# A change to a kernel

A Trainium2 kernel in Tile for eight cores. Each change is traced through the code before it is run; then its result is given, and at the end why.

## The inputs

From the reference program:

~~~python
D_MODEL = 1024
BATCH = 1
SEQ = 512
DEPTH = 1
N_HEADS = 8
HEAD_DIM = 64
N_KV_HEADS = 2
GQA_REP = N_HEADS // N_KV_HEADS
D_ATTN = N_HEADS * HEAD_DIM
D_KV = N_KV_HEADS * HEAD_DIM
D_CONV = D_MODEL - D_ATTN
N_CONV_GROUPS = 8
CONV_K = 3
D_MIX = D_ATTN + D_CONV
CMP_BLOCK = 32
CMP_STRIDE = 16
CMP_HIDDEN = 2 * HEAD_DIM
SEL_BLOCK = 64
N_SEL = 16
WINDOW = 512
Q_BLOCK = 128
N_BUCKETS = 32
MAX_DISTANCE = 128
EPS = 1e-6
NEG = -1e30
FORCE_SCORE = 1e3
IN_SPLITS = (D_ATTN, 6 * D_KV, 3 * N_HEADS, D_ATTN, D_CONV, D_CONV, D_CONV, D_CONV)
IN_COLS = sum(IN_SPLITS)
kernel_name = "hymba_nsa_shortconv_hybrid"
_drawn_inputs = setup_float32
def setup_float32(seed: int = 0) -> dict:
    key = jax.random.key(0)
    ks = jax.random.split(key, 16)
    f32 = jnp.float32
    nrm = lambda k, shape, scale: jax.random.normal(k, shape, f32) * scale
    return {
        "x": nrm(ks[0], (BATCH, SEQ, D_MODEL), 1.0),
        "norm_w": 1.0 + nrm(ks[1], (DEPTH, D_MODEL), 0.01),
        "w_in": nrm(ks[2], (DEPTH, D_MODEL, IN_COLS), D_MODEL ** -0.5),
        "w_ck1": nrm(ks[3], (DEPTH, CMP_BLOCK, HEAD_DIM, CMP_HIDDEN), (CMP_BLOCK * HEAD_DIM) ** -0.5),
        "w_ck2": nrm(ks[4], (DEPTH, CMP_HIDDEN, HEAD_DIM), CMP_HIDDEN ** -0.5),
        "pe_k": nrm(ks[5], (DEPTH, CMP_BLOCK, HEAD_DIM), 0.02),
        "w_cv1": nrm(ks[6], (DEPTH, CMP_BLOCK, HEAD_DIM, CMP_HIDDEN), (CMP_BLOCK * HEAD_DIM) ** -0.5),
        "w_cv2": nrm(ks[7], (DEPTH, CMP_HIDDEN, HEAD_DIM), CMP_HIDDEN ** -0.5),
        "pe_v": nrm(ks[8], (DEPTH, CMP_BLOCK, HEAD_DIM), 0.02),
        "conv_w": nrm(ks[9], (DEPTH, CONV_K, D_CONV), CONV_K ** -0.5),
        "w_out": nrm(ks[10], (DEPTH, D_MIX, D_MODEL), D_MIX ** -0.5),
        "rel_bias": nrm(ks[11], (N_BUCKETS, N_HEADS), 0.5),
        "final_norm_w": 1.0 + nrm(ks[12], (D_MODEL,), 0.01),
    }
def setup_float32(seed=0):
    import zlib
    import numpy as np
    out = dict(_drawn_inputs(seed))
    spreads = {}
    factors = {'norm_w': 6.722,
     'w_ck1': 21.088,
     'w_ck2': 19.969,
     'pe_k': 64.0,
     'pe_v': 64.0,
     'final_norm_w': 33.346,
     'w_cv1': 6.286,
     'w_cv2': 4.923,
     'rel_bias': 8.0}
    for name, (base, spread) in spreads.items():
        noise = np.random.default_rng([zlib.crc32(name.encode()), seed]).standard_normal(out[name].shape)
        drawn = base * np.exp(spread * noise) if base else spread * noise
        out[name] = __import__('jax').numpy.asarray(drawn.astype(out[name].dtype))
    for name, factor in factors.items():
        out[name] = (out[name] * factor).astype(out[name].dtype)
    return out
def setup_inputs():
    return {k: jnp.asarray(v).astype(jnp.bfloat16) for k, v in setup_float32(0).items()}
~~~

## The kernel

This version passes the check below.

~~~python
import math
import ml_dtypes
import numpy as np
import concourse.bass as bass
from concourse import mybir
from concourse.masks import make_identity
from concourse.replica_groups import get_dma_mask_from_physical, logical_to_physical_core_id
BF = mybir.dt.bfloat16
F32 = mybir.dt.float32
AF = mybir.ActivationFunctionType
ALU = mybir.AluOpType
AX = mybir.AxisListType
GROUPS = [list(range(8))]
NEG = -1e30
EPS = 1e-6
def input_shard_spec():
    eight = ("core_a", "core_b", "hbm")
    four = ("core_b", "hbm")
    return {
        "w_ck1": (None, four, None, None),
        "w_cv1": (None, four, None, None),
        "pe_k": (None, four, None),
        "pe_v": (None, four, None),
        "conv_w": (None, None, eight),
        "rel_bias": (None, eight),
    }
def _bucket(n):
    n = np.maximum(n, 0)
    nf = np.maximum(n, 1).astype(np.float32)
    large = 16 + (np.log(nf / np.float32(16)) / np.float32(math.log(8.0)) * np.float32(16)).astype(np.int32)
    return np.where(n < 16, n, np.minimum(large, 31))
def _onehot():
    dist = np.arange(1024) - 512
    onehot = np.zeros((33, 1024), np.float32)
    b = _bucket(dist)
    for i, d in enumerate(dist):
        if d < 0:
            onehot[32, i] = NEG
        else:
            onehot[b[i], i] = 1.0
    return onehot
def _popcount(m):
    return bin(m).count("1")
class _InOrder:
    def __init__(self, tc, engine, dmas):
        self._tc, self._engine, self._last, self._head, self._dmas = tc, engine, None, None, dmas
    def partition_id(self):
        block = self._tc.nc.cur_bb.bb
        n = len(block.instructions)
        pid = self._engine.partition_id()
        for i in block.instructions[n:]:
            if self._last is not None:
                self._tc.add_manual_dep(i, self._last.ins.name,
                                        mybir.DependencyInfo(mybir.DependencyClass.NoSync, mybir.DependencyReason.DATA),
                                        reason="program order")
            self._head = i.name
        self._last = None
        return pid
    def __getattr__(self, name):
        call = getattr(self._engine, name)
        def issue(*args, **kwargs):
            inst = call(*args, **kwargs)
            before = [self._last.ins.name if self._last is not None else self._head]
            if name == "dma_start" and self._dmas:
                before.append(self._dmas[-1].ins.name)
            for b in before:
                if b is not None:
                    self._tc.add_manual_dep(inst.ins, b,
                                            mybir.DependencyInfo(mybir.DependencyClass.NoSync, mybir.DependencyReason.DATA),
                                            reason="program order")
            self._last = inst
            if name == "dma_start":
                self._dmas.append(inst)
            return inst
        return issue
def kernel(tc, ins, outs):
    nc = tc.nc
    bf = ml_dtypes.bfloat16
    quad_np = (np.arange(128)[:, None] % 32 == np.arange(128)[None, :] % 32).astype(np.float32)
    d_onehot = nc.inline_tensor(_onehot().astype(bf), name="onehot_c")
    d_quad = nc.inline_tensor(quad_np, name="quad_c")
    d_vec = nc.dram_tensor("vec_scratch", [1024], BF, kind="Internal")
    x = ins["x"][0]
    w_in = ins["w_in"][0].rearrange("(k p) c -> p k c", p=128)
    out = outs[0][0]
    dmas = []
    pe, ve, ac, sp = (_InOrder(tc, e, dmas) for e in (nc.tensor, nc.vector, nc.scalar, nc.sync))
    gp = nc.gpsimd
    gq = _InOrder(tc, nc.gpsimd, [])
    pid_a = nc.scalar.partition_id()
    pid_s = nc.sync.partition_id()
    def after(inst, other):
        tc.add_manual_dep(inst.ins, other.ins.name,
                          mybir.DependencyInfo(mybir.DependencyClass.Sync, mybir.DependencyReason.DATA), reason="load order")
    with tc.sbuf_pool(name="sb", bufs=1) as sb, tc.psum_pool(name="ps", bufs=1) as pp:
        def psum(dt=F32):
            return pp.tile([128, 512] if dt == F32 else [128, 1024], dt, tag="b", name="pb", bufs=6)
        def psum_long():
            return pp.tile([128, 512], F32, tag="l", name="pl", bufs=2)
        def S(shape, dt, name):
            return sb.tile(shape, dt, name=name)
        ident = S([128, 128], BF, "ident")
        flip = S([128, 128], BF, "flip")
        oneh = S([33, 1024], BF, "oneh")
        rbt = S([33, 1], BF, "rbt")
        one = S([128, 4], F32, "one")
        warm = S([128, 512], BF, "warm")
        land = [S([128, 8, 256], BF, f"land{h}") for h in range(2)]
        ve.memset(one[:], 1.0)
        epst = S([128, 1], F32, "epst")
        ve.memset(epst[:], EPS)
        ve.memset(warm[:], 0.0)
        pid_v = ve.partition_id()
        gp.memset(rbt[32:33, :], 1.0)
        make_identity(nc, ident[:])
        gp.memset(flip[:], 0.0)
        gp.affine_select(out=flip[:], in_=flip[:], compare_op=ALU.not_equal, fill=1.0, base=-127, pattern=[[1, 128]], channel_multiplier=1)
        for h in range(2):
            ve.memset(land[h][:], 0.0)
        xt = [S([128, 1024], BF, f"x{n}") for n in range(4)]
        nwr = S([8, 128], BF, "nwr")
        wA = S([128, 8, 128], BF, "wA")
        wB = S([128, 8, 128], BF, "wB")
        wC = S([128, 8, 4, 64], BF, "wC")
        wZ = S([128, 8, 88], BF, "wZ")
        grp_a, grp_s = pid_a // 4, pid_s // 4
        def load_x(n):
            sp.dma_start(out=xt[n][:], in_=x[n * 128:(n + 1) * 128, :])
        def load_wc(s):
            dst = wC[:, :, s, :] if s < 4 else wZ[:, :, 0:64]
            return sp.dma_start(out=dst, in_=w_in[:, :, bass.ds(pid_s * 64 + (1816 + 512 * s if s < 4 else 1304), 64)])
        load_x(0)
        sp.dma_start(out=nwr[:], in_=ins["norm_w"][0].rearrange("(k p) -> k p", p=128))
        load_x(1)
        ac.dma_start(out=wB[:, :, 64:128], in_=w_in[:, :, bass.ds((pid_a % 4) * 128 + grp_a * 64 + 768, 64)])
        sp.dma_start(out=oneh[:], in_=d_onehot[:])
        sp.dma_start(out=rbt[0:32, :], in_=ins["rel_bias"][:])
        ac.dma_start(out=wB[:, :, 0:64], in_=w_in[:, :, bass.ds(grp_a * 64 + 640, 64)])
        load_x(2)
        load_x(3)
        ac.activation(one[:, 1:2], one[:, 0:1], AF.Sqrt)
        sp.dma_start(out=wA[:, :, 0:64], in_=w_in[:, :, bass.ds(pid_s * 64, 64)])
        sp.dma_start(out=wA[:, :, 64:128], in_=w_in[:, :, bass.ds(grp_s * 64 + 512, 64)])
        w1 = S([128, 8, 128], BF, "w1")
        per = S([8, 2, 64], BF, "per")
        w2 = S([128, 2, 64], BF, "w2")
        cwr = S([3, 64], BF, "cwr")
        def keep_warm(n):
            pw = psum()
            for _ in range(n):
                pe.matmul(pw[:], lhsT=warm[:, 0:128], rhs=warm[:], start=True, stop=True)
        keep_warm(6)
        nw = S([128, 8], F32, "nw")
        wAh = S([128, 8, 128], BF, "wAh")
        wAl = S([128, 8, 128], BF, "wAl")
        wBh = S([128, 8, 128], BF, "wBh")
        xT = S([128, 8, 512], BF, "xT")
        ss = S([128, 4], F32, "ss")
        junk = S([128, 1024], BF, "junk")
        p2 = psum_long()
        p1 = psum_long()
        def nw_bc(k0, k1, w):
            return nw[:, k0:k1].unsqueeze(2).to_broadcast([128, k1 - k0, w])
        def transposes(n):
            px = psum(BF)
            for k in range(8):
                pe.transpose(px[:, k * 128:(k + 1) * 128], xt[n][:, k * 128:(k + 1) * 128], ident[:])
            ve.tensor_copy(xT[:, :, n * 128:(n + 1) * 128], px[:].rearrange("p (k t) -> p k t", k=8))
            ac.activation(junk[:], xt[n][:], AF.Square, accum_out=ss[:, n:n + 1])
        def t2(n):
            for k in range(8):
                pe.matmul(p2[:, n * 128:(n + 1) * 128], lhsT=wBh[:, k, :], rhs=xT[:, k, n * 128:(n + 1) * 128], start=(k == 0), stop=(k == 7))
        transposes(0)
        pn = psum(BF)
        pe.transpose(pn[:, 0:8], nwr[:], ident[0:8, 0:8])
        ve.tensor_copy(nw[:], pn[:, 0:8])
        transposes(1)
        pv = psum()
        for c in range(8):
            pe.matmul(pv[:, c:c + 1], lhsT=oneh[:, c * 128:(c + 1) * 128], rhs=rbt[:], start=True, stop=True)
        keep_warm(2)
        vec = S([128, 8], BF, "vec")
        ve.tensor_copy(vec[:], pv[:, 0:8])
        ve.tensor_tensor(wBh[:, :, 64:128], wB[:, :, 64:128], nw_bc(0, 8, 64), op=ALU.mult)
        gp.tensor_tensor(wBh[:, :, 0:64], wB[:, :, 0:64], nw_bc(0, 8, 64), op=ALU.mult)
        sp.dma_start(out=d_vec[:].rearrange("(c p) -> p c", p=128), in_=vec[:])
        DT = S([128, 512], BF, "DT")
        qlb = S([95, 512], BF, "qlb")
        kb = S([95, 31], BF, "kb")
        sp.dma_start(out=w1[64:128, :, :], in_=ins["w_ck1"][0].rearrange("j d h -> d j h"))
        sp.dma_start(out=w1[0:64, :, :], in_=ins["w_cv1"][0].rearrange("j d h -> d j h"))
        sp.dma_start(out=per[:, 0, :], in_=ins["pe_v"][0])
        sp.dma_start(out=per[:, 1, :], in_=ins["pe_k"][0])
        sp.dma_start(out=cwr[:], in_=ins["conv_w"][0])
        sp.dma_start(out=DT[:], in_=bass.AP(tensor=d_vec, offset=385, ap=[[1, 128], [1, 512]]))
        load_wc(4)
        sp.dma_start(out=wZ[:, :, 64:88], in_=w_in[:, :, 1280:1304])
        sp.dma_start(out=qlb[64:95, :], in_=bass.AP(tensor=d_vec, offset=1, ap=[[16, 31], [1, 512]]))
        transposes(2)
        t2(0)
        transposes(3)
        t2(1)
        t2(2)
        t2(3)
        ms = S([128, 4], F32, "ms")
        sd = S([128, 4], F32, "sd")
        rstd = S([128, 4], F32, "rstd")
        rh = S([128, 2, 4], BF, "rh")
        ve.tensor_scalar(ms[:], ss[:], 1.0 / 1024, EPS, op0=ALU.mult, op1=ALU.add)
        ac.activation(sd[:], ms[:], AF.Sqrt)
        ve.tensor_tensor(wAh[:, 0:4, :], wA[:, 0:4, :], nw_bc(0, 4, 128), op=ALU.mult)
        ve.reciprocal(rstd[:], sd[:])
        ve.tensor_copy(rh[:, 0, :], rstd[:])
        ve.tensor_tensor(rh[:, 1, :], rstd[:], rh[:, 0, :], op=ALU.subtract)
        wAf = S([128, 8, 128], F32, "wAf")
        for c in (slice(0, 4), slice(4, 8)):
            gp.tensor_tensor(wAf[:, c, :], wA[:, c, :], nw_bc(c.start, c.stop, 128), op=ALU.mult)
        kvs = S([128, 512], BF, "kvs")
        kT = S([128, 512], BF, "kT")
        vT = S([128, 512], BF, "vT")
        kv_copy = ac.activation(kvs[64:128, :], p2[64:128, :], AF.Copy)
        for k in range(4, 8):
            ac.activation(wAh[:, k, :], wA[:, k, :], AF.Copy, scale=nw[:, k:k + 1])
        with tc.collective(replica_groups=GROUPS, shared_outs=[kT[:], vT[:]], sems=1, stream="kv") as cc:
            for arm in tc.SwitchCoreId([mybir.EngineType.Pool]):
                r = arm.logical % 8
                base = arm.logical - r
                g4 = base + (r // 4) * 4
                q4 = r % 4
                inc = 0
                dst = (kT if q4 % 2 == 0 else vT)[(q4 // 2) * 64:(q4 // 2) * 64 + 64, :]
                for o in range(4):
                    tgt = logical_to_physical_core_id(g4 + o, arm.node_id_4)
                    mask = get_dma_mask_from_physical(arm.pa.phys, tgt)
                    inc += _popcount(get_dma_mask_from_physical(tgt, arm.pa.phys))
                    cc.remote_dma(dst, kvs[64:128, :], remote_sem=cc.sems[0], pid=tgt % 8, routing_id=arm.pa.rid, dma_engine_mask=mask)
                cc.wait_inc(cc.sems[0], inc, acquire=[kT[:], vT[:]])
        after(load_wc(3), kv_copy)
        load_wc(0)
        load_wc(2)
        load_wc(1)
        sp.dma_start(out=w2[:, 0, :], in_=ins["w_ck2"][0])
        sp.dma_start(out=w2[:, 1, :], in_=ins["w_cv2"][0])
        for c in (slice(0, 4), slice(4, 8)):
            gp.tensor_tensor(wAl[:, c, :], wAf[:, c, :], wAh[:, c, :], op=ALU.subtract)
        for k in range(4):
            pe.matmul(p1[:], lhsT=wAh[:, k, :], rhs=xT[:, k, :], start=(k == 0), stop=False)
        pr = psum()
        for n in range(4):
            for v in range(2):
                pe.matmul(pr[:, n * 128:(n + 1) * 128], lhsT=rh[:, v, n:n + 1].to_broadcast([128, 128]), rhs=ident[:],
                          start=(v == 0), stop=(v == 1))
        for k in range(4, 8):
            pe.matmul(p1[:], lhsT=wAh[:, k, :], rhs=xT[:, k, :], start=False, stop=False)
        rbc = S([128, 512], F32, "rbc")
        ac.activation(rbc[:], pr[:], AF.Copy)
        ac.activation(one[:, 2:3], sd[:, 0:1], AF.Tanh)
        pbb = psum()
        for dl in range(4):
            pe.matmul(pbb[:, (3 - dl) * 128:(4 - dl) * 128], lhsT=DT[:, dl * 128:(dl + 1) * 128], rhs=flip[:], start=True, stop=True)
        BB = S([128, 512], F32, "BB")
        ac.activation(BB[:], pbb[:], AF.Copy)
        ppe = psum(BF)
        pe.transpose(ppe[:, 0:8], per[:].rearrange("j s d -> j (s d)"), ident[0:8, 0:8])
        pcw = psum(BF)
        for hf in range(2):
            pe.transpose(pcw[hf * 64:hf * 64 + 64, 0:3], cwr[:], ident[0:3, 0:3])
        segv = S([64, 8, 32], BF, "segv")
        segk = S([128, 2, 8, 32], BF, "segk")
        gp.memset(segk[64:128, 1], 0.0)
        gp.tensor_copy(kb[64:95, :], flip[0:31, 97:128])
        half = (pid_v % 4) // 2
        odd = (pid_v % 2) * 8
        def windows(t):
            return t[:].rearrange("p (a b) -> p a b", b=16)[:, bass.ds(half, 31), bass.ds(odd, 8)]
        xn = S([128, 8, 512], BF, "xn")
        for k in range(8):
            ve.tensor_scalar(xn[:, k, :], xT[:, k, :], nw[:, k:k + 1], None, op0=ALU.mult)
        rv, p1v, p2v = windows(rbc), windows(p1), windows(p2)
        sg = S([128, 8, 31], F32, "sg")
        qf = S([64, 512], F32, "qf")
        qh = S([128, 512], BF, "qh")
        def q_half(h):
            c = slice(h * 256, h * 256 + 256)
            ve.scalar_tensor_tensor(qh[0:64, c], p1[0:64, c], 0.125, rbc[0:64, c], op0=ALU.mult, op1=ALU.mult)
            ac.activation(qh[64:128, c], qh[0:64, c], AF.Copy)
        ve.tensor_tensor(segv[:, :, 0:31].rearrange("p j c -> p c j"), p2v[0:64], rv[0:64], op=ALU.mult)
        ve.tensor_copy(segk[64:128, 0, :, 31], ppe[64:128, 0:8])
        ve.tensor_copy(segv[:, :, 31], ppe[0:64, 0:8])
        cw = S([128, 3], F32, "cw")
        ve.tensor_scalar(cw[:], pcw[:, 0:3], 0.5, None, op0=ALU.mult)
        dg = S([128, 3, 128], BF, "dg")
        rst = S([128, 256], F32, "rst")
        rst2 = S([128, 256], F32, "rst2")
        ve.tensor_copy(rst[0:64, :], rbc[0:64, 0:256])
        ve.tensor_copy(rst[64:128, :], rbc[64:128, 256:512])
        for j in range(3):
            ve.tensor_scalar(dg[:, j, :], ident[:], cw[:, j:j + 1], None, op0=ALU.mult)
        ks = S([128, 512], BF, "ks")
        vs = S([128, 512], BF, "vs")
        for hf in range(2):
            c = slice(hf * 256, hf * 256 + 256)
            ve.tensor_tensor(ks[:, c], kT[:, c], rbc[:, c], op=ALU.mult)
        for hf in range(2):
            c = slice(hf * 256, hf * 256 + 256)
            gp.tensor_tensor(vs[:, c], vT[:, c], rbc[:, c], op=ALU.mult)
        gp.tensor_tensor(rst2[:], rst[:], rst[:], op=ALU.mult)
        for k in range(8):
            pe.matmul(p1[:], lhsT=wAl[:, k, :], rhs=xT[:, k, :], start=False, stop=(k == 7))
        pq = [None] * 5
        def conv_mm(s, k0=0, k1=8):
            if k0 == 0:
                pq[s] = psum()
            for k in range(k0, k1):
                for hf in range(2):
                    pe.matmul(pq[s][hf * 64:hf * 64 + 64, 0:256], lhsT=wC[:, k, s, :] if s < 4 else wZ[:, k, 0:64], rhs=xn[:, k, hf * 256:(hf + 1) * 256],
                              start=(k == 0), stop=(k == 7))
        mn = S([128, 8], F32, "mn")
        va = S([128, 4, 2, 64], BF, "va")
        den = S([128, 4, 3], F32, "den")
        rc = S([128, 4, 3], F32, "rc")
        cf = S([128, 4, 3], F32, "cf")
        tg = S([128, 4, 3], F32, "tg")
        po = [None, None]
        att = [dict() for _ in range(8)]
        def qk(a):
            i, s = a // 2, a % 2
            nk = (i + 1) * 128
            sl = slice(s * 64, s * 64 + 64)
            att[a]["S"] = psum()
            pe.matmul(att[a]["S"][:, 0:nk], lhsT=qh[sl, i * 128:(i + 1) * 128], rhs=ks[sl, 0:nk], start=True, stop=True)
        def soft_max(a):
            nk = (a // 2 + 1) * 128
            att[a]["N"] = S([128, nk], F32, f"ng{a}")
            ve.tensor_tensor_reduce(att[a]["N"][:], att[a]["S"][:, 0:nk], BB[:, 512 - nk:512], -1.0, 3e38, ALU.add, ALU.min, mn[:, a:a + 1])
        def soft_exp(a):
            i, s = a // 2, a % 2
            att[a]["P"] = S([128, (i + 1) * 128], BF, f"P{a}")
            ac.activation(att[a]["P"][:], att[a]["N"][:], AF.Exp, bias=mn[:, a:a + 1], scale=-1.0, accum_out=den[:, i, s + 1:s + 2])
        def soft(a):
            soft_max(a)
            soft_exp(a)
        def w_rc(i):
            ve.reciprocal(rc[:, i, 1:3], den[:, i, 1:3])
        def w_cf(i):
            ve.scalar_tensor_tensor(cf[:, i, 1:3], tg[:, i, 1:3], 1.0, rc[:, i, 1:3], op0=ALU.add, op1=ALU.mult)
        def w_rows(a):
            i, s = a // 2, a % 2
            att[a]["W"] = S([128, (i + 1) * 128], BF, f"W{a}")
            ve.tensor_scalar(att[a]["W"][:], att[a]["P"][:], cf[:, i, s + 1:s + 2], None, op0=ALU.mult)
        def ptr(a):
            att[a]["T"] = psum(BF)
            for j in range(a // 2 + 1):
                pe.transpose(att[a]["T"][:, j * 128:(j + 1) * 128], att[a]["W"][:, j * 128:(j + 1) * 128], ident[:])
        def evac(a):
            nk = (a // 2 + 1) * 128
            att[a]["PT"] = S([128, nk], BF, f"PT{a}")
            if a == 6:
                ve.tensor_copy(att[a]["PT"][:], att[a]["T"][:, 0:nk])
            else:
                ac.activation(att[a]["PT"][:], att[a]["T"][:, 0:nk], AF.Copy)
        def pvm(a):
            i, s = a // 2, a % 2
            h = i // 2
            if a % 4 == 0:
                po[h] = psum_long()
            for j in range(i + 1):
                pe.matmul(po[h][h * 64:h * 64 + 64, (i % 2) * 128:(i % 2) * 128 + 128], lhsT=va[:, j, s, :], rhs=att[a]["PT"][:, j * 128:(j + 1) * 128],
                          start=(a % 4 == 0 and j == 0), stop=False, tile_position=(0, h * 64))
        u = S([128, 258], BF, "u")
        vc = S([128, 64], BF, "vc")
        pcT = S([128, 512], BF, "pcT")
        gq.memset(vc[:], 0.0)
        gq.memset(pcT[:], 0.0)
        gp.memset(u[0:64, 0:2], 0.0)
        hp = S([128, 62], F32, "hp")
        hall = S([128, 4, 62], F32, "hall")
        zs = S([128, 256], F32, "zs")
        g3 = S([128, 4, 3, 1], F32, "g3")
        tz = S([128, 256], F32, "tz")
        zz = S([128, 256], F32, "zz")
        p1s = S([64, 512], F32, "p1s")
        ve.tensor_tensor(sg[64:128].rearrange("p j c -> p c j"), p1v[64:128], rv[64:128], op=ALU.mult)
        q_half(0)
        ac.activation(p1s[:], p1[0:64, :], AF.Copy, scale=0.125)
        gq.tensor_tensor(qf[:, 0:256], p1s[:, 0:256], rbc[0:64, 0:256], op=ALU.mult)
        ve.tensor_copy(segk[64:128, 0, :, 0:31], sg[64:128])
        pg = psum()
        for n in range(4):
            for k in range(8):
                pe.matmul(pg[:, n * 24:(n + 1) * 24], lhsT=xn[:, k, n * 128:(n + 1) * 128], rhs=wZ[:, k, 64:88], start=(k == 0), stop=(k == 7))
        ve.tensor_tensor(segk[64:128, 1, :, 0:31], sg[64:128], segk[64:128, 0, :, 0:31], op=ALU.subtract)
        ve.tensor_tensor(g3[:], pg[:, 0:96].rearrange("p (n b h) -> p n b h", n=4, h=8)[:, :, :, bass.ds(pid_v, 1)],
                         rstd[:].unsqueeze(2).unsqueeze(3).to_broadcast([128, 4, 3, 1]), op=ALU.mult)
        ac.activation(tg[:], g3[:].rearrange("p n b o -> p n (b o)"), AF.Tanh, scale=0.5)
        qk(0)
        qk(1)
        soft(0)
        phv = psum()
        for j in range(8):
            pe.matmul(phv[:, 0:32], lhsT=w1[0:64, j, :], rhs=segv[:, j, :], start=(j == 0), stop=(j == 7))
        ve.tensor_scalar(hp[:, 31:62], phv[:, 0:31], phv[:, 31:32], None, op0=ALU.add)
        ph = psum()
        for v in range(2):
            for j in range(8):
                pe.matmul(ph[:, 0:32], lhsT=w1[64:128, j, :], rhs=segk[64:128, v, j, :], start=(v == 0 and j == 0), stop=(v == 1 and j == 7))
        qk(2)
        hp_last = ve.tensor_scalar(hp[:, 0:31], ph[:, 0:31], ph[:, 31:32], None, op0=ALU.add)
        soft(1)
        conv_mm(4)
        with tc.collective(replica_groups=GROUPS, shared_outs=[hall[:]], sems=1, stream="hid") as cc:
            for arm in tc.SwitchCoreId([mybir.EngineType.Pool]):
                r = arm.logical % 8
                base = arm.logical - r
                g4 = base + (r // 4) * 4
                inc = 0
                for o in range(4):
                    tgt = logical_to_physical_core_id(g4 + o, arm.node_id_4)
                    mask = get_dma_mask_from_physical(arm.pa.phys, tgt)
                    inc += _popcount(get_dma_mask_from_physical(tgt, arm.pa.phys))
                    cc.remote_dma(hall[:, r % 4, :], hp[:], remote_sem=cc.sems[0], pid=tgt % 8, routing_id=arm.pa.rid, dma_engine_mask=mask)
                cc.wait_inc(cc.sems[0], inc, acquire=[hall[:]])
        wo = S([128, 8, 1024], BF, "wo")
        wo_src = ins["w_out"][0].rearrange("(b r p) c -> b p r c", b=2, p=64)
        for q in range(4):
            for hf in range(2):
                d = sp.dma_start(out=wo[hf * 64:hf * 64 + 64, 2 * q:2 * q + 2, :], in_=wo_src[hf][:, 2 * q:2 * q + 2, :])
                if q == 0 and hf == 0:
                    after(d, hp_last)
        quad = S([128, 128], F32, "quad")
        sp.dma_start(out=quad[:], in_=d_quad[:])
        fwb = S([128, 256], BF, "fwb")
        xres = S([128, 2, 256], BF, "xres")
        for g in range(4):
            sp.dma_start(out=fwb[g * 32:g * 32 + 32, :],
                         in_=ins["final_norm_w"][g * 256:(g + 1) * 256].unsqueeze(0).to_broadcast([32, 256]))
        for g in range(4):
            sp.dma_start(out=xres[g * 32:g * 32 + 32, :, :],
                         in_=x.rearrange("(h r) c -> r h c", h=2)[bass.ds(pid_s * 32, 32), :, g * 256:(g + 1) * 256])
        def conv_evac(s, name):
            t = S([128, 256], F32, name)
            ac.activation(t[:], pq[s][:, 0:256], AF.Copy)
            return t
        q_half(1)
        qk(3)
        soft(2)
        after(gq.tensor_tensor(qf[:, 256:512], p1s[:, 256:512], rbc[0:64, 256:512], op=ALU.mult), hp_last)
        gq.tensor_tensor(qlb[0:64, :], qf[:], qh[0:64, :], op=ALU.subtract)
        qk(4)
        zr = conv_evac(4, "zr")
        gq.tensor_tensor(zs[:], zr[:], rst[:], op=ALU.mult)
        pvt = psum(BF)
        for n in range(4):
            pe.transpose(pvt[:, n * 128:(n + 1) * 128], vs[:, n * 128:(n + 1) * 128], ident[:])
        soft(3)
        conv_mm(3)
        w_rc(0)
        w_cf(0)
        w_rows(0)
        cz = S([128, 256], F32, "cz")
        m1 = S([128, 256], F32, "m1")
        tcz = S([128, 256], F32, "tcz")
        conv_mm(0)
        hs = S([128, 2, 31], F32, "hs")
        ht = S([128, 2, 31], F32, "ht")
        h2 = S([128, 2, 31], F32, "h2")
        hh = S([128, 2, 31], BF, "hh")
        hl = S([128, 2, 31], BF, "hl")
        ve.reduce_sum(hs[:].rearrange("p s c -> p (s c)"), hall[:].rearrange("p s c -> p c s"), axis=AX.X)
        ac.activation(va[:], pvt[:, 0:512].rearrange("p (n s d) -> p n s d", n=4, s=2), AF.Copy)
        ac.activation(ht[:], hs[:], AF.Tanh, scale=0.5)
        soft_max(4)
        w_rows(1)
        ve.scalar_tensor_tensor(h2[:], ht[:], 1.0, hs[:], op0=ALU.add, op1=ALU.mult)
        w_rc(1)
        ve.tensor_copy(hh[:], h2[:])
        w_cf(1)
        ve.tensor_tensor(hl[:], h2[:], hh[:], op=ALU.subtract)
        w_rows(2)
        w_rows(3)
        czr = conv_evac(3, "czr")
        gq.tensor_tensor(cz[:], czr[:], rst[:], op=ALU.mult)
        gq.tensor_tensor(m1[:], czr[:], rst2[:], op=ALU.mult)
        soft_exp(4)
        pk = psum()
        for v, src in enumerate((hh, hl)):
            pe.matmul(pk[0:64, 0:31], lhsT=w2[:, 0, :], rhs=src[:, 0, :], start=(v == 0), stop=(v == 1))
        for v, src in enumerate((hh, hl)):
            pe.matmul(pk[0:31, 64:128], lhsT=src[:, 1, :], rhs=w2[:, 1, :], start=(v == 0), stop=(v == 1))
        qk(5)
        qk(6)
        ptr(0)
        ptr(1)
        khl = S([128, 31], BF, "khl")
        ve.tensor_scalar(kb[0:64, :], pk[0:64, 0:31], 0.5, None, op0=ALU.mult)
        ac.activation(vc[0:31, :], pk[0:31, 64:128], AF.Copy, scale=0.5)
        ve.scalar_tensor_tensor(khl[64:128, :], pk[0:64, 0:31], 0.5, kb[0:64, :], op0=ALU.mult, op1=ALU.subtract)
        ve.tensor_copy(khl[0:64, :], kb[0:64, :])
        ac.activation(tz[:], zs[:], AF.Tanh, scale=0.5)
        gq.tensor_tensor(zz[:], tz[:], zs[:], op=ALU.mult)
        gq.tensor_tensor(zz[:], zz[:], zs[:], op=ALU.add)
        soft(5)
        evac(0)
        evac(1)
        hS = conv_evac(0, "hS")
        hS2 = S([128, 256], F32, "hS2")
        gq.tensor_tensor(hS2[:], hS[:], rst2[:], op=ALU.mult)
        wz = S([128, 256], F32, "wz")
        wzb = S([128, 256], F32, "wzb")
        pc = psum()
        for i in range(4):
            isl = slice(i * 128, (i + 1) * 128)
            o = pc[:, i * 32:i * 32 + 31]
            pe.matmul(o, lhsT=qlb[:, isl], rhs=kb[:], start=True, stop=False)
            pe.matmul(o, lhsT=qh[:, isl], rhs=khl[:], start=False, stop=True)
        soft(6)
        ptr(2)
        ptr(3)
        qk(7)
        conv_mm(2)
        conv_mm(1)
        pcv = pc[:, 0:128].rearrange("p (n c) -> p n c", n=4)[:, :, 0:31]
        mc = S([128, 4], F32, "mc")
        sc = S([128, 4, 31], F32, "sc")
        pcx = S([128, 4, 31], F32, "pcx")
        pcw_ = S([128, 4, 31], BF, "pcw_")
        ve.tensor_reduce(mc[:], pcv, axis=AX.X, op=ALU.max)
        w_rc(2)
        ve.tensor_scalar(mc[:], mc[:], -1e25, None, op0=ALU.max)
        w_cf(2)
        ve.tensor_tensor(sc[:], pcv, mc[:].unsqueeze(2).to_broadcast([128, 4, 31]), op=ALU.subtract)
        ac.activation(pcx[:], sc[:], AF.Exp)
        evac(2)
        ac.activation(tcz[:], cz[:], AF.Tanh, scale=0.5)
        soft(7)
        evac(3)
        ve.reduce_sum(den[:, :, 0], pcx[:], axis=AX.X)
        w_rows(4)
        ve.tensor_scalar(den[:, :, 0], den[:, :, 0], 1e-30, None, op0=ALU.max)
        w_rows(5)
        ve.reciprocal(rc[:, :, 0], den[:, :, 0])
        ve.tensor_tensor(u[:, 2:258], pq[2][:, 0:256], hS2[:], op=ALU.mult)
        ve.scalar_tensor_tensor(cf[:, :, 0], tg[:, :, 0], 1.0, rc[:, :, 0], op0=ALU.add, op1=ALU.mult)
        ve.tensor_copy(u[64:128, 0:2], u[0:64, 256:258])
        ve.tensor_tensor(pcw_[:], pcx[:], cf[:, :, 0:1].to_broadcast([128, 4, 31]), op=ALU.mult)
        pvm(0)
        pvm(1)
        pvm(2)
        pvm(3)
        py = psum()
        for j in range(3):
            pe.matmul(py[:, 0:256], lhsT=dg[:, j, :], rhs=u[:, j:j + 256], start=(j == 0), stop=(j == 2))
        pct = psum(BF)
        for i in range(4):
            pe.transpose(pct[0:31, i * 128:(i + 1) * 128], pcw_[:, i, :], ident[:])
        ac.activation(pcT[0:31, :], pct[0:31, 0:512], AF.Copy)
        ve.scalar_tensor_tensor(wz[:], tcz[:], 1.0, m1[:], op0=ALU.add, op1=ALU.mult)
        w_rc(3)
        ve.tensor_tensor(wzb[:], pq[1][:, 0:256], wz[:], op=ALU.mult)
        w_cf(3)
        def pvc(i):
            h = i // 2
            pe.matmul(po[h][h * 64:h * 64 + 64, (i % 2) * 128:(i % 2) * 128 + 128], lhsT=vc[:], rhs=pcT[:, i * 128:(i + 1) * 128],
                      start=False, stop=(i % 2 == 1), tile_position=(0, h * 64))
        w_rows(6)
        w_rows(7)
        ptr(4)
        ptr(5)
        pvc(0)
        pvc(1)
        ptr(6)
        ptr(7)
        evac(4)
        evac(5)
        evac(7)
        res = [S([128, 256], BF, f"res{h}") for h in range(2)]
        fs, fd, fr = ([S([128, 1], F32, f"{n}{h}") for h in range(2)] for n in ("fs", "fd", "fr"))
        pf = [None, None]
        def open_project(h):
            pf[h] = psum()
            pe.matmul(pf[h][:, 0:256], lhsT=ident[:], rhs=xres[:, h, :], start=True, stop=False)
        def project(h, r0=0, r1=8):
            for r in range(r0, r1):
                for g in range(4):
                    pe.matmul(pf[h][g * 32:g * 32 + 32, 0:256], lhsT=mall[h][:, r, :], rhs=wo[:, r, g * 256:(g + 1) * 256], start=False, stop=(r == 7),
                              tile_position=(0, g * 32))
        def row_sum(h):
            sq = S([128, 256], F32, f"sq{h}")
            ac.activation(sq[:], pf[h][:, 0:256], AF.Square, accum_out=fs[h][:])
            pq2 = psum()
            pe.matmul(pq2[:, 0:1], lhsT=quad[:], rhs=fs[h][:], start=True, stop=True)
            ac.activation(fd[h][:], pq2[:, 0:1], AF.Sqrt, scale=1.0 / 1024, bias=epst[:, 0:1])
        def norm_out(h):
            ve.reciprocal(fr[h][:], fd[h][:])
            ve.scalar_tensor_tensor(res[h][:], pf[h][:, 0:256], fr[h][:], fwb[:], op0=ALU.mult, op1=ALU.mult)
        mix = [S([128, 256], BF, f"mix{h}") for h in range(2)]
        mall = [S([128, 8, 32], BF, f"mall{h}") for h in range(2)]
        def attn_half(h):
            hsl = slice(h * 64, h * 64 + 64)
            ve.scalar_tensor_tensor(mix[h][0:64, :], po[h][hsl, 0:256], 0.25, zz[hsl, :], op0=ALU.mult, op1=ALU.mult)
        def conv_half(h):
            hsl = slice(h * 64, h * 64 + 64)
            ve.tensor_tensor(mix[h][64:128, :], py[hsl, 0:256], wzb[hsl, :], op=ALU.mult)
        def exchange(h):
            with tc.collective(replica_groups=GROUPS, shared_outs=[mall[h][:]], sems=1, stream=f"a2a{h}") as cc:
                inc = cc.remote_dma_broadcast_einops(mall[h][:], mix[h][:].rearrange("p (s f) -> p s f", s=8), remote_sem=cc.sems[0], rearrange="R p S f -> S p R f")
                cc.wait_inc(cc.sems[0], inc, acquire=[mall[h][:]])
        conv_half(0)
        attn_half(0)
        exchange(0)
        evac(6)
        open_project(0)
        pvm(4)
        pvm(5)
        pvm(6)
        pvm(7)
        pvc(2)
        pvc(3)
        conv_half(1)
        attn_half(1)
        exchange(1)
        open_project(1)
        def gather():
            with tc.collective(replica_groups=GROUPS, shared_outs=[land[0][:], land[1][:]], sems=4, stream="out") as cc:
                for arm in tc.SwitchCoreId([mybir.EngineType.Pool]):
                    r = arm.logical % 8
                    base = arm.logical - r
                    p0 = logical_to_physical_core_id(base, arm.node_id_4)
                    mask = get_dma_mask_from_physical(arm.pa.phys, p0)
                    inc = sum(_popcount(get_dma_mask_from_physical(logical_to_physical_core_id(base + o, arm.node_id_4), p0)) for o in range(8))
                    pieces = [(h, c) for h in range(2) for c in range(2)]
                    for h, c in pieces:
                        cc.remote_dma(land[h][c * 64:c * 64 + 64, r, :], res[h][c * 64:c * 64 + 64, :], remote_sem=cc.sems[2 * h + c], pid=p0 % 8, routing_id=arm.pa.rid, dma_engine_mask=mask)
                    if r == 0:
                        for h, c in pieces:
                            cc.wait_inc(cc.sems[2 * h + c], inc, acquire=[land[h][c * 64:c * 64 + 64, :, :]])
        def store(h):
            for g in range(4):
                eng = sp if g % 2 == 0 else ac
                eng.dma_start(out=out[h * 256:(h + 1) * 256, g * 256:(g + 1) * 256].rearrange("(r p) f -> p r f", p=32), in_=land[h][g * 32:g * 32 + 32, :, :])
        ac.activation(one[:, 3:4], one[:, 0:1], AF.Sqrt)
        project(0)
        project(1, 0, 5)
        row_sum(0)
        project(1, 5, 8)
        norm_out(0)
        row_sum(1)
        norm_out(1)
        gather()
        store(0)
        store(1)
~~~

## The check

Each version is built for the chip and then run in the instruction-level simulator with its race detector on. The run must end, and the outputs must be finite and agree with the reference within bounds. A version can fail by a data race, a semaphore race, a deadlock, NaN or inf, wrong values, a read of memory that it has not written, or a refusal by the build. The simulator fills memory that was never written with NaN and refuses most reads of bytes that still belong to an earlier tile. Tile gives a tile its slot at its first write; tiles of one tag take their slots in the order in which the code first writes them, while other ready work may be reordered; a deadlock over slots is found when the kernel is built. The race detector takes semaphore waits and drains, with what follows from them, as order. Queue order serves between TensorE's matmuls and transposes, except in the row-tile case below; on another engine it does not order a compute instruction's write after an earlier compute instruction's read, whatever the distance. It also counts as data races, when nothing orders them, two engines on one PSUM bank and 32-partition quadrant, reads included; two matmuls from different row tiles of one tiling mode into one bank and quadrant; and two Pool instructions in which different Q7 cores both read or both write the same 16 partitions, the cores being counted from each operand's start partition. A wait on an engine's compute instruction covers its earlier compute instructions. Most reads of SBUF or PSUM bytes last written under another tensor's name are refused, padding included.

## Change 1, to the kernel above

~~~diff
--- before.py
+++ after.py
@@ -327,12 +327,12 @@
             i, s = a // 2, a % 2
             nk = (i + 1) * 128
             sl = slice(s * 64, s * 64 + 64)
-            att[a]["S"] = psum()
-            pe.matmul(att[a]["S"][:, 0:nk], lhsT=qh[sl, i * 128:(i + 1) * 128], rhs=ks[sl, 0:nk], start=True, stop=True)
+            att[a]["S"] = psum()[:, 0:nk]
+            pe.matmul(att[a]["S"], lhsT=qh[sl, i * 128:(i + 1) * 128], rhs=ks[sl, 0:nk], start=True, stop=True)
         def soft_max(a):
             nk = (a // 2 + 1) * 128
             att[a]["N"] = S([128, nk], F32, f"ng{a}")
-            ve.tensor_tensor_reduce(att[a]["N"][:], att[a]["S"][:, 0:nk], BB[:, 512 - nk:512], -1.0, 3e38, ALU.add, ALU.min, mn[:, a:a + 1])
+            ve.tensor_tensor_reduce(att[a]["N"][:], att[a]["S"], BB[:, 512 - nk:512], -1.0, 3e38, ALU.add, ALU.min, mn[:, a:a + 1])
         def soft_exp(a):
             i, s = a // 2, a % 2
             att[a]["P"] = S([128, (i + 1) * 128], BF, f"P{a}")
@@ -348,17 +348,30 @@
             i, s = a // 2, a % 2
             att[a]["W"] = S([128, (i + 1) * 128], BF, f"W{a}")
             ve.tensor_scalar(att[a]["W"][:], att[a]["P"][:], cf[:, i, s + 1:s + 2], None, op0=ALU.mult)
-        def ptr(a):
+        def ptr(i):
+            nk = (i + 1) * 128
+            T = psum(BF)
+            for s in range(2):
+                for j in range(i + 1):
+                    pe.transpose(T[:, s * nk + j * 128:s * nk + (j + 1) * 128], att[2 * i + s]["W"][:, j * 128:(j + 1) * 128], ident[:])
+            att[2 * i]["T"] = T
+        def ptr_one(a):
             att[a]["T"] = psum(BF)
             for j in range(a // 2 + 1):
                 pe.transpose(att[a]["T"][:, j * 128:(j + 1) * 128], att[a]["W"][:, j * 128:(j + 1) * 128], ident[:])
-        def evac(a):
+        def evac(i):
+            nk = (i + 1) * 128
+            t = S([128, 2 * nk], BF, f"PT{i}")
+            ac.activation(t[:], att[2 * i]["T"][:, 0:2 * nk], AF.Copy)
+            att[2 * i]["PT"], att[2 * i + 1]["PT"] = t[:, 0:nk], t[:, nk:2 * nk]
+        def evac_one(a):
             nk = (a // 2 + 1) * 128
-            att[a]["PT"] = S([128, nk], BF, f"PT{a}")
-            if a == 6:
-                ve.tensor_copy(att[a]["PT"][:], att[a]["T"][:, 0:nk])
+            t = S([128, nk], BF, f"PTa{a}")
+            if a % 2 == 0:
+                ve.tensor_copy(t[:], att[a]["T"][:, 0:nk])
             else:
-                ac.activation(att[a]["PT"][:], att[a]["T"][:, 0:nk], AF.Copy)
+                ac.activation(t[:], att[a]["T"][:, 0:nk], AF.Copy)
+            att[a]["PT"] = t[:]
         def pvm(a):
             i, s = a // 2, a % 2
             h = i // 2
@@ -482,6 +495,12 @@
         gq.tensor_tensor(cz[:], czr[:], rst[:], op=ALU.mult)
         gq.tensor_tensor(m1[:], czr[:], rst2[:], op=ALU.mult)
         soft_exp(4)
+        hS = conv_evac(0, "hS")
+        hS2 = S([128, 256], F32, "hS2")
+        gq.tensor_tensor(hS2[:], hS[:], rst2[:], op=ALU.mult)
+        ac.activation(tz[:], zs[:], AF.Tanh, scale=0.5)
+        gq.tensor_tensor(zz[:], tz[:], zs[:], op=ALU.mult)
+        gq.tensor_tensor(zz[:], zz[:], zs[:], op=ALU.add)
         pk = psum()
         for v, src in enumerate((hh, hl)):
             pe.matmul(pk[0:64, 0:31], lhsT=w2[:, 0, :], rhs=src[:, 0, :], start=(v == 0), stop=(v == 1))
@@ -490,23 +509,16 @@
         qk(5)
         qk(6)
         ptr(0)
-        ptr(1)
         khl = S([128, 31], BF, "khl")
         ve.tensor_scalar(kb[0:64, :], pk[0:64, 0:31], 0.5, None, op0=ALU.mult)
-        ac.activation(vc[0:31, :], pk[0:31, 64:128], AF.Copy, scale=0.5)
         ve.scalar_tensor_tensor(khl[64:128, :], pk[0:64, 0:31], 0.5, kb[0:64, :], op0=ALU.mult, op1=ALU.subtract)
         ve.tensor_copy(khl[0:64, :], kb[0:64, :])
-        ac.activation(tz[:], zs[:], AF.Tanh, scale=0.5)
-        gq.tensor_tensor(zz[:], tz[:], zs[:], op=ALU.mult)
-        gq.tensor_tensor(zz[:], zz[:], zs[:], op=ALU.add)
+        ac.activation(vc[0:31, :], pk[0:31, 64:128], AF.Copy, scale=0.5)
+        evac(0)
         soft(5)
-        evac(0)
-        evac(1)
-        hS = conv_evac(0, "hS")
-        hS2 = S([128, 256], F32, "hS2")
-        gq.tensor_tensor(hS2[:], hS[:], rst2[:], op=ALU.mult)
         wz = S([128, 256], F32, "wz")
         wzb = S([128, 256], F32, "wzb")
+        ptr(1)
         pc = psum()
         for i in range(4):
             isl = slice(i * 128, (i + 1) * 128)
@@ -514,8 +526,6 @@
             pe.matmul(o, lhsT=qlb[:, isl], rhs=kb[:], start=True, stop=False)
             pe.matmul(o, lhsT=qh[:, isl], rhs=khl[:], start=False, stop=True)
         soft(6)
-        ptr(2)
-        ptr(3)
         qk(7)
         conv_mm(2)
         conv_mm(1)
@@ -530,26 +540,22 @@
         w_cf(2)
         ve.tensor_tensor(sc[:], pcv, mc[:].unsqueeze(2).to_broadcast([128, 4, 31]), op=ALU.subtract)
         ac.activation(pcx[:], sc[:], AF.Exp)
-        evac(2)
+        evac(1)
         ac.activation(tcz[:], cz[:], AF.Tanh, scale=0.5)
         soft(7)
-        evac(3)
         ve.reduce_sum(den[:, :, 0], pcx[:], axis=AX.X)
         w_rows(4)
         ve.tensor_scalar(den[:, :, 0], den[:, :, 0], 1e-30, None, op0=ALU.max)
         w_rows(5)
         ve.reciprocal(rc[:, :, 0], den[:, :, 0])
+        ve.scalar_tensor_tensor(cf[:, :, 0], tg[:, :, 0], 1.0, rc[:, :, 0], op0=ALU.add, op1=ALU.mult)
+        ve.tensor_tensor(pcw_[:], pcx[:], cf[:, :, 0:1].to_broadcast([128, 4, 31]), op=ALU.mult)
         ve.tensor_tensor(u[:, 2:258], pq[2][:, 0:256], hS2[:], op=ALU.mult)
-        ve.scalar_tensor_tensor(cf[:, :, 0], tg[:, :, 0], 1.0, rc[:, :, 0], op0=ALU.add, op1=ALU.mult)
         ve.tensor_copy(u[64:128, 0:2], u[0:64, 256:258])
-        ve.tensor_tensor(pcw_[:], pcx[:], cf[:, :, 0:1].to_broadcast([128, 4, 31]), op=ALU.mult)
         pvm(0)
         pvm(1)
         pvm(2)
         pvm(3)
-        py = psum()
-        for j in range(3):
-            pe.matmul(py[:, 0:256], lhsT=dg[:, j, :], rhs=u[:, j:j + 256], start=(j == 0), stop=(j == 2))
         pct = psum(BF)
         for i in range(4):
             pe.transpose(pct[0:31, i * 128:(i + 1) * 128], pcw_[:, i, :], ident[:])
@@ -564,15 +570,16 @@
                       start=False, stop=(i % 2 == 1), tile_position=(0, h * 64))
         w_rows(6)
         w_rows(7)
-        ptr(4)
-        ptr(5)
+        ptr(2)
+        py = psum()
+        for j in range(3):
+            pe.matmul(py[:, 0:256], lhsT=dg[:, j, :], rhs=u[:, j:j + 256], start=(j == 0), stop=(j == 2))
         pvc(0)
         pvc(1)
-        ptr(6)
-        ptr(7)
-        evac(4)
-        evac(5)
-        evac(7)
+        ptr_one(6)
+        ptr_one(7)
+        evac(2)
+        evac_one(7)
         res = [S([128, 256], BF, f"res{h}") for h in range(2)]
         fs, fd, fr = ([S([128, 1], F32, f"{n}{h}") for h in range(2)] for n in ("fs", "fd", "fr"))
         pf = [None, None]
@@ -608,7 +615,7 @@
         conv_half(0)
         attn_half(0)
         exchange(0)
-        evac(6)
+        evac_one(6)
         open_project(0)
         pvm(4)
         pvm(5)
~~~

### Trace

Step 1. The hunks, in order.
- `qk`/`soft_max`: `att[a]["S"]` becomes a sliced view of a tag "b" PSUM tile; shapes are unchanged.
- `ptr(i)`/`evac(i)`: now handle both heads of a query block, in one PSUM bank and one SBUF tile `PT{i}`. `ptr_one`/`evac_one` keep the single form, in `PTa{a}`.
- After `soft_exp(4)`: `hS`, `hS2`, `tz` and both `zz` operations move ahead of `pk`.
- The `pk` area: one `ptr(0)`; `vc` after `khl`; `evac(0)` before `soft(5)`; `ptr(1)` before `pc`; the old `ptr(2)`, `ptr(3)` are removed.
- The softmax tail: `evac(1)` replaces two evacuations; `cf` and `pcw_` move before `u`; `py` moves.
- The end: `ptr(2)`, `py`, `pvc(0)`, `pvc(1)`, `ptr_one(6)`, `ptr_one(7)`, `evac(2)`, `evac_one(7)`, and later `evac_one(6)`.

Step 2. Does the view in `qk` change extents? For a=0, nk=128, and `psum()[:, 0:nk]` is columns 0:128 of [128,512]. For a=7, nk=512, the whole bank. `pe.matmul(att[a]["S"], ...)` writes nk columns and `tensor_tensor_reduce` reads the same view beside `BB[:, 512 - nk:512]`. The operands are the old ones.

Step 3. The packed transposes, by hand.
- i=0: nk=128; s=0 writes T[0:128] from W0, s=1 writes T[128:256] from W1.
- i=1: nk=256; s=0 fills 0:512 minus the upper half, that is 0:256 from W2, and s=1 fills 256:512 from W3.
- i=2: nk=384; s=1, j=2 ends at 384+384=768 of 1024 bf16 columns, or 1536 of 2048 bytes.

Every innermost run is 128 elements at an even start, so the transposes' two-at-a-time word writes land in place. By the Trainium skill's PSUM page a 2-byte transpose clears the bank's bits and overwrites; no accumulation group shares these banks, so nothing is lost. `evac(i)` reads exactly `0:2*nk`, all of it written.

Step 4. Does every `pvm(a)` meet its own data? `att[2*i]["PT"]` is t[0:nk] and `att[2*i+1]["PT"]` is t[nk:2nk]. For a=3, i=1: t[256:512], j=0 and 1, which matches W3. For a=5: t[384:768], j=0..2. a=6 and 7 use `t[:]` of 512 columns from `evac_one`, with `att[a]["T"]` set by `ptr_one`. Calls: evac 0 and 1 precede `pvm(0)`; `evac(2)`, `evac_one(7)` and `evac_one(6)` precede `pvm(4)`. All eight are covered once. `ptr(3)` and `evac(3)` are nowhere called under the new meaning.

Step 5. SBUF names and size: the old PT tiles took 2·2·(128+256+384+512)=5120 bytes per partition. New: 512+1024+1536+1024+1024=5120. Names PT0, PT1, PT2, PTa6, PTa7 are distinct, so no bufs=1 slot is contested and there is no growth.

Step 6. Can the six "b" slots deadlock? The new first-write order from `qk(4)` to pf1: qk4, pvt, conv3, conv0, pk, qk5, qk6, T0, T1, pc, qk7, conv2, conv1, pct, T2, py, T6, T7, pf0, pf1.

Vector order: soft_max(4), w_rows 1–3, kb, khl, soft_max(5), soft_max(6), mc, sc, soft_max(7), w_rows 4 and 5, pcw_, u, wz, wzb, w_rows 6 and 7, conv_half(0), attn_half(0), evac_one(6).

Scalar order: va, ht, czr, exp4, hS, tz, vc, evac(0), exp5, exp6, pcx, evac(1), tcz, exp7, pcT, evac(2), evac_one(7).

- At pk: qk4, pvt, conv3 and conv0 are read by soft_max(4), va, czr and hS, none of which needs pk or later. conv0 is released earlier than before.
- pk through pc are six tiles, so qk7 needs one release. pk's readers kb, khl and vc need only pk.
- conv2 and conv1 need two more: qk5 goes by soft_max(5), T0 by evac(0), qk6 by soft_max(6). None waits for qk7.
- pct: conv2 and conv1 may be live, and qk7; pc, T1 and the rest free themselves. `pcw_` needs pcx and `cf`, which come from pc, so there is no loop.
- py needs u, which reads conv2 and `hS2`; neither needs pct.
- T6 needs w_rows(6), behind wzb, which reads conv1. tcz for wz stands behind evac(1).
- At pf0: T2, py, T6, T7 at most, so five with pf0. Before pf1, T2 must serve `pvm(4)` through evac(2), and T6 through evac_one(6), which stands behind attn_half(0), which needs `pvc(1)`, issued earlier.

Every release runs backward in the order, and no cycle forms.

Step 7. The long slots: `po[0]` follows p2 or p1; p2 is read by `kv_copy` and `segv`, p1 by `q_half(1)` and `p1s`, long before `pvm(0)`. `po[1]` opens at `pvm(4)`. Only the TensorE work between changes.

Step 8. Does moving `py` between `pvm` and `pvc` break the open accumulation in `po[0]`? `py` and T2 are their own live tiles, and two live tiles share no bank. `pvc` goes on with start=False at row 0 and full K, the same row tile as `pvm`. The `first_mm` of `py` clears only its own bank.

Step 9. The bank pair on `pk`: the vector engine reads `pk[0:64, ...]` for kb and khl, the scalar engine reads `pk[0:31, 64:128]` for vc, in one bank and quadrant. Both reads at once would count as a conflict. Tile serializes same-bank pairs of two engines within a tensor, reads included, so vc waits for khl; khl does not wait for vc. The packed T has only TensorE writes and one scalar read, which waits on the last transpose.

Step 10. Pool: order is cz, m1, hS2, zz, zz. `hS2` needs hS, which the scalar queue issues after exp4; exp4 needs soft_max(4), not Pool work after m1. `tz` needs zs, issued earlier on Pool. Each new neighbour covers 128 partitions from partition 0 in SBUF, so each Q7 core keeps its own 16 partitions. The second `zz` reads and writes in place, tracked by Tile.

Step 11. Moved vector operations: `cf[:, :, 0]` reads `rc[:, :, 0]`, written the line before, and `tg`; `pcw_` reads it next. `u` still has `hS2` and conv2, and its carry copy follows the write of `u[0:64, 256:258]`. `ve` is program-ordered without sync, but Tile inserts the data waits. `vc[0:31]` is still ahead of `pvc(0)`, after the `gq.memset`.

Step 12. Operand legality: `evac` is a scalar read of PSUM bf16 into SBUF; `evac_one(6)` is the same on the vector engine. Matmul operands are slices of SBUF tiles starting at partition 0. Nothing new writes PSUM from another engine.

Step 13. Weighing: no fault was found. The riskiest new access is the shared bank of `ptr(i)`, whose head offset must agree between `s * nk + j * 128` and `t[:, nk:2 * nk]`; that line closes it. The next risk, the slot order, closes with step 6. The forecast is a pass.

Verdict before the run: it passes the check (chance of passing: 92 in 100).

### Result

The version passed the check.

## Why change 1 passed

A near version failed with a data race:

~~~text
concourse.bass_interp.WorkerRaceCondition: Worker process crashed during simulation: 5 (exit code 1), 6 (exit code 1), 7 (exit code 1), 8 (exit code 1)
[cut]
~~~

From that version to this one:

~~~diff
--- before.py
+++ after.py
@@ -328,9 +328,5 @@
             nk = (i + 1) * 128
             sl = slice(s * 64, s * 64 + 64)
-            if i < 2 and s == 1:
-                att[a]["S"] = att[a - 1]["S2"]
-            else:
-                t = psum()
-                att[a]["S"], att[a]["S2"] = t[:, 0:nk], t[:, 256:256 + min(nk, 256)]
+            att[a]["S"] = psum()[:, 0:nk]
             pe.matmul(att[a]["S"], lhsT=qh[sl, i * 128:(i + 1) * 128], rhs=ks[sl, 0:nk], start=True, stop=True)
         def soft_max(a):
~~~

The place most easily broken is the one `psum()` tile per score matmul. `qk(0)` and `qk(1)` take their operands from `sl = slice(s * 64, s * 64 + 64)`: partitions 0 to 63, then 64 to 127. They are two K=64 row tiles of one tiling mode. Both write all 128 output partitions, hence all four quadrants, and they stand next to each other on TensorE.

`att[a]["S"] = psum()[:, 0:nk]` gives each its own tile, and two live tiles never share a bank. The original kernel's `att[a]["S"] = psum()` kept them apart in the same way.

The near version took `att[a - 1]["S2"]` for a=1 and a=3: columns from 256 of the neighbour's bank. The columns were disjoint, but the bank and quadrants were the same. The check's rule decides this: queue order serves between TensorE's matmuls and transposes, except between two matmuls from different row tiles of one tiling mode into one bank and quadrant. The Trainium skill's PSUM page states the hazard for the chip, where such pairs raise the collision error or give wrong sums. The message shows only that workers 5 to 8 crashed with a race and names no pair, so a=0 with a=1 is likely, and a=2 with a=3 possible.

Packing the transposes is safe from this: each reads all 128 partitions of `W`, so there is one row tile.

The trace in hindsight. The forecast was right. Steps 3, 4 and 6 decided it: offsets 768 columns and 1536 bytes recount, as do the 5120 bytes of step 5, and the slot order holds. Step 7's "Only the TensorE work between changes" is false: `hS`, `tz` and the `PT` evacuations on the scalar engine, and `pcw_` on the vector engine, move too; the long slots are unaffected. Step 2 tested extents and operands in `qk` but not the two row tiles at partitions 0 and 64, the risk that the near version met; step 8 tested row tiles only for `po[0]`. Step 12's "Matmul operands are slices of SBUF tiles starting at partition 0" holds for the new `PT` slices but not for `qk` at odd a, whose `qh[sl, ...]` and `ks[sl, 0:nk]` start at partition 64. The pass settles the slot order in the build and, in the simulator, the shared bank of `pk`.

To carry over. When scores of two heads on partitions 0 to 63 and 64 to 127 are moved between PSUM tiles, check that their K=64 matmuls never write one bank and quadrant unordered; disjoint columns do not separate row tiles.
